# A change to a kernel

A Trainium2 kernel in Tile for eight cores. Each change is traced through the code before it is run; then its result is given, and at the end why.

## The inputs

From the reference program:

~~~python
D_MODEL = 1024
BATCH = 1
SEQ = 512
DEPTH = 2
CHUNK = 64
Q_BLOCK = 128
EPS = 1e-6
ML_HEADS = 4
ML_HD = 256
ML_W = ML_HEADS * ML_HD
ML_CONV = 4
GLA_HEADS = 4
GLA_DK = 64
GLA_DV = 128
GLA_WK = GLA_HEADS * GLA_DK
GLA_W = GLA_HEADS * GLA_DV
GLA_RANK = 16
GLA_TAU = 16.0
DSA_HEADS = 4
DSA_HD = 128
DSA_W = DSA_HEADS * DSA_HD
IDX_HEADS = 8
IDX_DIM = 64
TOPK_MAX = 256
REL_BUCKETS = 32
REL_MAX_DIST = 128
D_MIX = ML_W + GLA_W + DSA_W
COLUMN_LAYOUT = (
    ('ml_q', ML_W), ('ml_k', ML_W), ('ml_v', ML_W), ('ml_o', ML_W), ('ml_z', ML_W),
    ('ml_i', ML_HEADS), ('ml_f', ML_HEADS),
    ('gla_q', GLA_WK), ('gla_k', GLA_WK), ('gla_v', GLA_W), ('gla_a', GLA_RANK), ('gla_r', GLA_W),
    ('dsa_q', DSA_W), ('dsa_k', DSA_W), ('dsa_v', DSA_W), ('dsa_z', DSA_W),
    ('idx_q', IDX_HEADS * IDX_DIM), ('idx_k', IDX_DIM), ('idx_w', IDX_HEADS),
)
N_IN = sum(width for _, width in COLUMN_LAYOUT)
kernel_name = 'hybrid_mlstm_gla_dsa_block'
def setup_float32(seed: int = 0) -> dict:
    key = jax.random.key(0)
    ks = jax.random.split(key, 16)
    f32 = jnp.float32
    def nrm(k, shape, scale):
        return jax.random.normal(k, shape, f32) * scale
    x = nrm(ks[0], (BATCH, SEQ, D_MODEL), 1.0)
    norm_g = 1.0 + nrm(ks[1], (DEPTH, D_MODEL), 0.02)
    w_in = nrm(ks[2], (DEPTH, D_MODEL, N_IN), D_MODEL ** -0.5)
    ml_conv_w = nrm(ks[3], (DEPTH, ML_CONV, 2 * ML_W), ML_CONV ** -0.5)
    ml_conv_b = nrm(ks[4], (DEPTH, 2 * ML_W), 0.02)
    ml_b_i = nrm(ks[5], (DEPTH, ML_HEADS), 0.1)
    ml_b_f = jnp.linspace(3.0, 6.0, ML_HEADS, dtype=f32)[None, :] + nrm(ks[6], (DEPTH, ML_HEADS), 0.1)
    ml_norm_g = 1.0 + nrm(ks[7], (DEPTH, ML_W), 0.02)
    gla_w_a = nrm(ks[8], (DEPTH, GLA_RANK, GLA_WK), GLA_RANK ** -0.5)
    gla_b_a = nrm(ks[9], (DEPTH, GLA_WK), 0.02)
    gla_norm_g = 1.0 + nrm(ks[10], (DEPTH, GLA_W), 0.02)
    dsa_q_g = 1.0 + nrm(ks[11], (DEPTH, DSA_HD), 0.02)
    dsa_k_g = 1.0 + nrm(ks[12], (DEPTH, DSA_HD), 0.02)
    w_out = nrm(ks[13], (DEPTH, D_MIX, D_MODEL), D_MIX ** -0.5)
    rel_bias = nrm(ks[14], (REL_BUCKETS, DSA_HEADS), 0.2)
    return {'x': x, 'norm_g': norm_g, 'w_in': w_in, 'ml_conv_w': ml_conv_w, 'ml_conv_b': ml_conv_b,
            'ml_b_i': ml_b_i, 'ml_b_f': ml_b_f, 'ml_norm_g': ml_norm_g, 'gla_w_a': gla_w_a,
            'gla_b_a': gla_b_a, 'gla_norm_g': gla_norm_g, 'dsa_q_g': dsa_q_g, 'dsa_k_g': dsa_k_g,
            'w_out': w_out, 'rel_bias': rel_bias}
def setup_float32(seed=0):
    import zlib
    import numpy as np
    out = dict(_drawn_inputs(seed))
    spreads = {}
    factors = {'ml_conv_b': 7.647,
     'ml_b_i': 64.0,
     'ml_norm_g': 4.67,
     'gla_b_a': 8.0,
     'gla_norm_g': 7.009,
     'dsa_q_g': 8.0,
     'dsa_k_g': 8.0,
     'rel_bias': 19.316}
    for name, (base, spread) in spreads.items():
        noise = np.random.default_rng([zlib.crc32(name.encode()), seed]).standard_normal(out[name].shape)
        drawn = base * np.exp(spread * noise) if base else spread * noise
        out[name] = jnp.asarray(drawn.astype(out[name].dtype))
    for name, factor in factors.items():
        out[name] = (out[name] * factor).astype(out[name].dtype)
    return out
def setup_inputs():
    return {k: jnp.asarray(v).astype(jnp.bfloat16) for k, v in setup_float32(0).items()}
~~~

## The kernel

This version passes the check below. Parts that the changes do not touch are left out, as marked.

~~~python
import math
import numpy as np
import ml_dtypes
from concourse import mybir, bass
ACT = mybir.ActivationFunctionType
ALU = mybir.AluOpType
AX = mybir.AxisListType
bf = mybir.dt.bfloat16
f32 = mybir.dt.float32
EPS = 1e-6
G8 = [list(range(8))]
OFF = {}
# ... lines 13 to 18 left out
    OFF[_n] = _o
    _o += _w
ML = dict(q=0, k=256, v=512, o=768, z=1024, i=1280, f=1281, dk=1282, dv=1410)
GD = dict(iq=0, ik=512, iw=576, gq=584, gk=648, gv=712, gr=840, ga=968, dq=984, dz=1496)
# ... lines 23 to 53 left out
def kernel(tc, ins, outs):
    nc = tc.nc
    V, S, P, T, SY = nc.vector, nc.scalar, nc.gpsimd, nc.tensor, nc.sync
    pid = nc.partition_id()
    hd = pid % 4
# ... lines 59 to 61 left out
    c_idf = nc.inline_tensor(np.eye(128, dtype=np.float32), name="c_idf")
# ... lines 63 to 72 left out
    with tc.sbuf_pool(name="sb", bufs=1) as sp, tc.psum_pool(name="ps", bufs=1) as pp, tc.tile_pool(name="dr", bufs=1, space=bass.MemoryType.DRAM) as dp:
        def mm(shape=(128, 512)):
            return pp.tile(list(shape), f32, name="mm", tag="mm", bufs=4)
        def tp(shape=(128, 512)):
            return pp.tile(list(shape), bf, name="tp", tag="tp", bufs=2)
        def ac(shape=(128, 512)):
            return pp.tile(list(shape), f32, name="ac", tag="ac", bufs=2)
        def tpf(shape=(128, 512)):
            return pp.tile(list(shape), f32, name="tpf", tag="tp", bufs=2)
        pools = [sp]
        def st(shape, dt=f32, name=None, **kw):
            return pools[-1].tile(list(shape), dt, name=name, **kw)
        def keep(shape, dt=f32, name=None, **kw):
            return sp.tile(list(shape), dt, name=name, tag=name, **kw)
        def local(fn, nm, *a):
            with tc.sbuf_pool(name=nm, bufs=1, reuse_waits="tile") as q:
                pools.append(q)
                fn(*a)
                pools.pop()
        xs = st([128, 4, 1024], bf, "xs", tag="big")
        xv = ins["x"][0].rearrange("(n p) d -> p n d", p=128)
        idb = st([128, 128], bf, "idb")
# ... lines 95 to 122 stand in the diff
        P.memset(mhalf[:], -0.5)
        W = [st([128, 8, WCOLS], bf, f"W{l}") for l in range(2)]
        wo = [st([128, 16, 128], bf, f"wo{l}") for l in range(2)]
        ysA = st([128, 512], bf, "ysA")
        ysB = st([128, 512], bf, "ysB")
        kvs = st([128, 1024], bf, "kvs")
# ... lines 129 to 136 stand in the diff
            P.tensor_scalar(out, in_, 1.0 / n, EPS, ALU.mult, ALU.add)
            P.tensor_tensor(out=out, in0=out, in1=mhalf[: out.shape[0], : out.shape[1]], op=ALU.pow)
        rs = st([128, 4], f32, "rs")
        hrs = st([128, 4], f32, "hrs")
        rs2 = st([128, 4], f32, "rs2")
        rsh = st([128, 4], f32, "rsh")
# ... lines 143 to 193 stand in the diff
        def load(l, dst, src, n):
            wv = ins["w_in"][l].rearrange("(k p) c -> p k c", p=128)
            return W[l][:, :, dst:dst + n], wv[:, :, src]
        def ml_loads(l):
            def ld(nm):
                o, i = load(l, ML[nm], bass.ds(hd * 256 + OFF["ml_" + nm], 256), 256)
                SY.dma_start(out=o, in_=i)
            c = Ctx()
            for nm, col in (("dk", "dsa_k"), ("dv", "dsa_v")):
                o, i = load(l, ML[nm], bass.ds(hd * 128 + OFF[col], 128), 128)
# ... lines 204 to 222 stand in the diff
            SY.dma_start(out=c.g[:], in_=ins["ml_norm_g"][l][bass.ds(hd * 256, 256)].rearrange("(d p) -> p d", p=128))
            return c
        def gd_loads(l, c, part):
            def small(o, i):
                SY.dma_start(out=o, in_=i)
            def head(nm, col, n):
                o, i = load(l, GD[nm], bass.ds(hd * n + OFF[col], n), n)
# ... lines 230 to 252 left out
            else:
                for nm in ("z", "q"):
                    o, i = load(l, GD["d" + nm], slice(OFF["dsa_" + nm], OFF["dsa_" + nm] + 512), 512)
                    SY.dma_start(out=o, in_=i)
        def wo_loads(l):
            cs = bass.ds(pid * 128, 128)
            w = ins["w_out"][l]
            for a in range(2):
                SY.dma_start(out=wo[l][:, 8 * a:8 * a + 8, :], in_=w[1024 * a:1024 * a + 1024, cs].rearrange("(k p) c -> p k c", p=128))
        def proj(c, w, ct):
# ... lines 263 to 269 stand in the diff
        def ml1(l, c):
# ... lines 271 to 307 stand in the diff
            V.tensor_copy(biff[:], c.bif[:])
            c.gf = gf = st([128, 2], f32, "gf")
            V.tensor_copy(gf[:], c.g[:])
# ... lines 311 to 346 stand in the diff
                V.scalar_tensor_tensor(qk[:], th[:], 1.0, cv[:], ALU.add, ALU.mult)
                c.qk[ct] = qk
            def pa_(n):
                pa = mm()
                for k in range(8):
                    T.matmul(pa[:], lhsT=X[k][:, n * 128:(n + 1) * 128], rhs=w[:, k, 512:1024], start=k == 0, stop=k == 7)
                S.activation(c.vt[:, n, 0:256], pa[:, 0:256], ACT.Copy, scale=rs[:, n:n + 1])
                S.activation(c.to[:, n, :], pa[:, 256:512], ACT.Tanh, scale=hrs[:, n:n + 1])
# ... lines 355 to 361 left out
            def gate0():
                V.tensor_scalar(li[:], ifc[:, 0, :], biff[:, 0:1], None, ALU.add)
                V.tensor_scalar(xf[:], ifc[:, 1, :], biff[:, 1:2], None, ALU.add)
                S.activation(t1[:], xf[:], ACT.Abs)
                S.activation(t1[:], t1[:], ACT.Exp, scale=-1.0)
                S.activation(t1[:], t1[:], ACT.Ln, bias=1.0)
                lf = c.lf
                V.scalar_tensor_tensor(lf[:, 0:4], xf[:], 0.0, t1[:], ALU.min, ALU.subtract)
                V.tensor_copy(lf[:, 5:6], lf[:, 0:1])
                V.tensor_tensor(lf[:, 6:7], lf[:, 0:1], lf[:, 1:2], ALU.add)
                V.tensor_tensor(lf[:, 7:8], lf[:, 6:7], lf[:, 2:3], ALU.add)
            def gate1():
                lf = c.lf
                Fp = tpf((128, 4))
                T.matmul(Fp[:], lhsT=trif, rhs=lf[:, 0:4], start=True, stop=False)
                T.matmul(Fp[:], lhsT=onesf[:], rhs=lf[:, 4:8], start=False, stop=True)
                V.tensor_copy(Fs[:], Fp[:])
                V.tensor_tensor(a[:], li[:], Fs[:], ALU.subtract)
                V.tensor_copy(ab[:], a[:].unsqueeze(2).to_broadcast([128, 4, 128]))
            def gate2():
                Ap = tpf()
                for n in range(4):
                    T.matmul(Ap[:, n * 128:(n + 1) * 128], lhsT=ab[:, n, :], rhs=idf[:], start=True, stop=True)
                Mb = st([128, 4, 128], f32, "Mb")
                c.Mf = Mb[:].rearrange("p a b -> p (a b)")
                V.tensor_tensor_scan(c.Mf, Ap[:], zer[:].to_broadcast([128, 512]), 0.0, ALU.max, ALU.max)
                c.Md = st([128, 4, 128], f32, "Md")
                V.tensor_tensor(c.Md[:], Mb[:], mskf.unsqueeze(1).to_broadcast([128, 4, 128]), ALU.add)
                mx = st([128, 4, 128], f32, "mx")
                V.tensor_tensor(mx[:], Mb[:], idf[:].unsqueeze(1).to_broadcast([128, 4, 128]), ALU.mult)
                Mc = st([128, 4], f32, "Mc")
                V.tensor_reduce(Mc[:], mx[:], AX.X, ALU.add)
# ... lines 394 to 412 stand in the diff
            ml3(c)
        def ml_qk(c):
            c.Wt = []
            for i in range(4):
                n = 512 - 128 * i
                E = st([128, n], f32, f"E{i}", tag=f"E{i}")
                S.activation(E[:, 0:128], c.Md[:, i, :], ACT.Exp, scale=-1.0, bias=c.a[:, i:i + 1])
# ... lines 420 to 427 left out
        def ml3(c):
            Wt = c.Wt
            w4 = st([128, 4, 256], f32, "w4", tag="w4")
# ... lines 431 to 434 left out
            for n in range(4):
                ps = mm()
                for i in range(n + 1):
                    T.matmul(ps[:, 0:257], lhsT=Wt[i][:, 128 * (n - i):128 * (n - i) + 128], rhs=c.vt[:, i, 0:257], start=i == 0, stop=i == n)
# ... lines 439 to 455 stand in the diff
            V.tensor_scalar(ysB[:], pts[1][:], c.gf[:, 1:2], None, ALU.mult)
        def gd1(l, c):
# ... lines 458 to 478 stand in the diff
            S.activation(sgn[:], pw[:], ACT.Sign)
            dsg = st([128, 8, 128], bf, "dsg")
            V.tensor_tensor(dsg[:], idb[:].unsqueeze(1).to_broadcast([128, 8, 128]), sgn[:].unsqueeze(2).to_broadcast([128, 8, 128]), ALU.mult)
            iqT = st([128, 4, 128], bf, "iqT")
            for q2 in range(2):
                ps = mm((128, 256))
                for q in range(2):
                    for k in range(8):
# ... lines 487 to 492 stand in the diff
                pr = slice(64 * (h % 2), 64 * (h % 2) + 64)
                T.matmul(qs[h][:], lhsT=iqT[pr, h // 2, :], rhs=ikT[pr, :], start=True, stop=True)
                rh = st([128, 512], bf, "rh", tag="rh", bufs=4)
                if h % 2 == 0:
                    S.activation(rh[:], qs[h][:], ACT.Relu, scale=aiw[:, h:h + 1])
# ... lines 498 to 506 left out
            def vra(n, k0=0, k1=8):
                if k0 == 0:
                    vp[n] = tpf()
                for k in range(k0, k1):
                    T.matmul(vp[n][:, 0:272], lhsT=X[k][:, n * 128:(n + 1) * 128], rhs=w[:, k, GD["gv"]:GD["gv"] + 272], start=k == 0, stop=k == 7)
            def vra_out(n):
                ps = vp[n]
                S.activation(c.at[:, n, :], ps[:, 256:272], ACT.Copy, scale=rs[:, n:n + 1])
# ... lines 515 to 534 stand in the diff
            sm = st([128, 512], f32, "sm")
            q = st([128, 8], f32, "qst")
            V.scalar_tensor_tensor(sm[:], sc[:], 1.0, radm[:], ALU.mult, ALU.mult, accum_out=q[:, 0:1])
            sn = st([128, 512], f32, "sn")
            P.tensor_tensor(out=sn[:], in0=sm[:], in1=admT[:, 0:512], op=ALU.add)
# ... lines 540 to 546 left out
            V.scalar_tensor_tensor(q[:, 5:6], q[:, 4:5], rowc[:, 2:3], q[:, 1:2], ALU.mult, ALU.add)
            V.reciprocal(q[:, 7:8], q[:, 6:7])
            V.tensor_scalar(c.s[:], sn[:], q[:, 5:6], q[:, 7:8], ALU.add, ALU.mult)
        def bias_stores():
            SY.dma_start(out=scr[:].rearrange("(p f) -> p f", p=128), in_=bsb[:].rearrange("p a b -> p (a b)"))
            skew = scr[127:127 + 128 * 2559].rearrange("(p f) -> p f", f=2559)
            for h in range(4):
# ... lines 554 to 566 stand in the diff
            P.tensor_tensor(out=c.tr[:], in0=c.tr[:], in1=c.rr[:], op=ALU.mult)
            P.tensor_tensor(out=c.rr[:], in0=c.rr[:], in1=c.tr[:], op=ALU.add)
            pat = tp()
            for n in range(4):
                T.transpose(pat[0:16, n * 128:(n + 1) * 128], c.at[:, n, :], idb[:])
            aT = st([16, 512], bf, "aT")
            S.activation(aT[:], pat[0:16, :], ACT.Copy)
# ... lines 574 to 595 left out
            pq = mm()
# ... lines 597 to 646 left out
            V.tensor_tensor(qkI[:], pq[:].rearrange("p (a b) -> p a b", a=4), Ex[:], ALU.mult)
        def gd3(l, c, kvr):
            uu, pe_, gv, rr, smf, cc8, ju, qkI = c.uu, c.pe, c.gv, c.rr, c.smf, c.cc8, c.ju, c.qkI
            L = []
            def logits(h):
                ps = mm()
# ... lines 653 to 670 stand in the diff
            V.tensor_scalar(cc8[:, 2:3], cc8[:, 1:2], 7.0, None, ALU.min)
            j8 = st([128, 8], f32, "j8")
            V.scalar_tensor_tensor(j8[:], io8[:, 0:8], cc8[:, 2:3], m8[:], ALU.is_equal, ALU.mult, accum_out=cc8[:, 3:4])
            mneg = st([128, 512], bf, "mneg")
# ... lines 675 to 680 stand in the diff
            kBt = st([128, 4, 64], bf, "kBt")
            S.activation(kBt[:].rearrange("p a b -> p (a b)"), ptb[:, 0:256], ACT.Copy)
            sps = tpf()
            for n in range(3):
                T.matmul(sps[0:64, n * 128:(n + 1) * 128], lhsT=kBt[:, n, :], rhs=gv[:, n, :], start=True, stop=True)
# ... lines 686 to 692 stand in the diff
            yd = st([128, 4, 128], bf, "yd")
# ... lines 694 to 700 left out
            pts = {}
# ... lines 702 to 705 left out
            def trp(h):
                pts[h] = tp()
                for n in range(4):
                    T.transpose(pts[h][:, n * 128:(n + 1) * 128], Pm[h][:, n * 128:(n + 1) * 128], idb[:])
            def cpt(h):
                V.tensor_copy(PT[h][:], pts[h][:])
            def pv(h):
                for n in range(4):
# ... lines 714 to 728 stand in the diff
            cpt(0)
            for n in range(4):
                on = o[:, n * 128:(n + 1) * 128]
                T.matmul(on, lhsT=AT[:, n, :], rhs=gv[:, n, :], start=True, stop=n == 0)
                if n > 0:
                    T.matmul(on, lhsT=qkB[0:64, n, :], rhs=Sb[:, n - 1, :], start=False, stop=True)
# ... lines 735 to 757 left out
            for n in range(4):
                V.scalar_tensor_tensor(yg[:, n, :], o[:, n * 128:(n + 1) * 128], sso[:, n:n + 1], rr[:, n, :], ALU.mult, ALU.mult)
                T.transpose(pty[:, n * 128:(n + 1) * 128], yg[:, n, :], idb[:])
            S.activation(ysB[:], pty[:], ACT.Copy, scale=smf[:, 1:2])
        admT = st([128, 1024], bf, "admT")
        rowc = st([128, 4], f32, "rowc")
        io8 = st([128, 10], f32, "io8")
        gown = st([128, 1], bf, "gown")
# ... lines 766 to 772 stand in the diff
                if body is not None:
                    body()
                cc.wait_inc(cc.sems[0], inc, acquire=[dst[:]])
        def const_loads():
            SY.dma_start(out=trm[:], in_=c_tri[:, :])
            SY.dma_start(out=admT[:], in_=c_adm[bass.ds(hd * 128, 128), :])
            SY.dma_start(out=rowc[:], in_=c_row[bass.ds(hd * 128, 128), :])
            SY.dma_start(out=io8[:], in_=c_io[:, :])
# ... lines 781 to 788 left out
        for l in range(2):
            c = ctx[l][1]
            with tc.If(pid < 4) as cond:
                if l == 0:
                    ctx[0][0] = ml_loads(0)
                    const_loads()
                local(ml1, f"ml1_{l}", l, ctx[l][0])
# ... lines 796 to 806 stand in the diff
                    gd_loads(1, c, 3)
                with tc.manual_schedule(engines=GE):
                    local(gd1, f"gd1_{l}", l, c)
            kvr = st([128, 8, 1024], bf, "kvr", tag="big")
            def second():
                with tc.If(pid < 4) as cond:
                    if l == 0:
                        ctx[1][0] = ml_loads(1)
                    local(ml2, f"ml2_{l}", l, ctx[l][0])
                with cond.Else():
                    with tc.manual_schedule(engines=GE):
# ... lines 818 to 828 left out
            yA = st([128, 8, 512], bf, "yA", tag="yA")
            yB = st([128, 8, 512], bf, "yB", tag="yB")
            with tc.collective(replica_groups=G8, shared_outs=[yA[:], yB[:]], sems=2) as cc:
                pat_ = "R p f -> S p R f"
                ia = cc.remote_dma_broadcast_einops(yA[:], ysA[:], remote_sem=cc.sems[0], repeat=pat_)
                ib = cc.remote_dma_broadcast_einops(yB[:], ysB[:], remote_sem=cc.sems[1], repeat=pat_)
                cc.wait_inc(cc.sems[0], ia, acquire=[yA[:]])
# ... lines 836 to 841 stand in the diff
                    gd_loads(1, ctx[1][1], 1)
                wo_loads(1)
                ps = mm()
                for h in range(4):
                    T.matmul(ps[:], lhsT=wo[0][:, 2 * h, :], rhs=yA[:, h, :], start=h == 0, stop=False)
                    T.matmul(ps[:], lhsT=wo[0][:, 12 + h, :], rhs=yA[:, 4:8, h * 128:(h + 1) * 128], start=False, stop=False)
# ... lines 848 to 854 left out
                sq = st([128, 512], bf, "sq")
# ... lines 856 to 867 left out
                X = [rxx[:, k, 0:512] for k in range(8)]
                Xall = rxx[:, :, 0:512]
            else:
                pq = [mm((128, 256)) for _ in range(2)]
                for n in range(4):
                    o = pq[n // 2][:, (n % 2) * 128:(n % 2) * 128 + 128]
                    sl = slice(n * 128, (n + 1) * 128)
                    if n % 2 == 0:
                        T.matmul(pq[n // 2][:], lhsT=zerb[:, 0:128], rhs=onesb[:, 0:256], start=True, stop=False)
                    for h in range(4):
                        T.matmul(o, lhsT=yA[:, h, sl], rhs=wo[1][:, 2 * h, :], start=False, stop=False)
                        T.matmul(o, lhsT=yA[:, 4 + n, h * 128:(h + 1) * 128], rhs=wo[1][:, 12 + h, :], start=False, stop=False)
                    T.matmul(o, lhsT=x1[:, sl], rhs=idf[:], start=False, stop=False)
# ... lines 881 to 898 stand in the diff
                        )
        region.__exit__(None, None, None)
~~~

## The check

Each version is built for the chip and then run in the instruction-level simulator with its race detector on. The run must end, and the outputs must be finite and agree with the reference within bounds. A version can fail by a data race, a semaphore race, a deadlock, NaN or inf, wrong values, a read of memory that it has not written, or a refusal by the build. The simulator fills memory that was never written with NaN and refuses most reads of bytes that still belong to an earlier tile. Tile gives a tile its slot at its first write; tiles of one tag take their slots in the order in which the code first writes them, while other ready work may be reordered; a deadlock over slots is found when the kernel is built. The race detector takes semaphore waits and drains, with what follows from them, as order. Queue order serves between TensorE's matmuls and transposes, except in the row-tile case below; on another engine it does not order a compute instruction's write after an earlier compute instruction's read, whatever the distance. It also counts as data races, when nothing orders them, two engines on one PSUM bank and 32-partition quadrant, reads included; two matmuls from different row tiles of one tiling mode into one bank and quadrant; and two Pool instructions in which different Q7 cores both read or both write the same 16 partitions, the cores being counted from each operand's start partition. A wait on an engine's compute instruction covers its earlier compute instructions. Most reads of SBUF or PSUM bytes last written under another tensor's name are refused, padding included.

## Change 1, to the kernel above

~~~diff
--- before.py
+++ after.py
@@ -95,28 +95,27 @@
         S.dma_start(out=idb[:], in_=c_idb[:, :])
         for n in range(4):
             SY.dma_start(out=xs[:, n, :], in_=xv[:, n, :])
+        zer = st([128, 1], f32, "zer")
+        V.memset(zer[:], 0.0)
+        biasT = st([128, 4, 512], bf, "biasT")
+        V.memset(biasT[:, 0, :], 0.0)
+        scra = st([128, 1], f32, "scra")
+        S.activation(scra[:], zer[:], ACT.Tanh)
         ohs = st([32, 640], bf, "ohs")
         rbs = st([32, 4], bf, "rbs")
+        g0 = st([128, 8], bf, "g0")
+        idf = st([128, 128], f32, "idf")
+        S.dma_start(out=g0[:], in_=ins["norm_g"][0].rearrange("(k p) -> p k", p=128))
         S.dma_start(out=ohs[:], in_=c_oh[:, bass.ds(384 - hd * 128, 640)])
         S.dma_start(out=rbs[:], in_=ins["rel_bias"][:, :])
-        g0 = st([128, 8], bf, "g0")
-        S.dma_start(out=g0[:], in_=ins["norm_g"][0].rearrange("(k p) -> p k", p=128))
-        idf = st([128, 128], f32, "idf")
-        S.dma_start(out=idf[:], in_=c_idf[:, :])
         trm = st([128, 256], f32, "trm")
         trif, mskf = trm[:, 0:128], trm[:, 128:256]
-        biasT = st([128, 4, 512], bf, "biasT")
-        V.memset(biasT[:, 0, :], 0.0)
-        zer = st([128, 1], f32, "zer")
-        V.memset(zer[:], 0.0)
-        scra = st([128, 1], f32, "scra")
-        S.activation(scra[:], zer[:], ACT.Tanh)
         onesf = st([128, 128], f32, "onesf")
         V.memset(onesf[:], 1.0)
         onesb = st([1, 512], bf, "onesb")
-        V.memset(onesb[:], 1.0)
+        P.memset(onesb[:], 1.0)
         zerb = st([1, 128], bf, "zerb")
-        V.memset(zerb[:], 0.0)
+        P.memset(zerb[:], 0.0)
         onecol = st([128, 1], bf, "onecol")
         V.memset(onecol[:], 1.0)
         mhalf = st([128, 4], f32, "mhalf")
@@ -129,8 +128,9 @@
         P.memset(kvs[:], 0.0)
         scr = dp.tile([128 * 2560], bf, name="scr")
         g0f = st([128, 8], f32, "g0f")
-        def warm_pe(k):
-            ps = mm()
+        def warm_pe(k, ps=None):
+            if ps is None:
+                ps = mm()
             for _ in range(k):
                 T.matmul(ps[:], lhsT=biasT[:, 0, 0:128], rhs=biasT[:, 0, :], start=True, stop=True)
         def rsq(out, in_, n):
@@ -143,51 +143,51 @@
         rbc = st([128, 512], f32, "rbc")
         PE = mybir.EngineType.PE
         POOL = mybir.EngineType.Pool
+        def rs_vec():
+            V.tensor_scalar(hrs[:], rs[:], 0.5, None, ALU.mult)
+            V.tensor_tensor(rs2[:], rs[:], rs[:], ALU.mult)
+            V.tensor_scalar(rsh[:], rs2[:], 0.5, None, ALU.mult)
         def rs_small(l):
             if l == 1:
                 V.tensor_reduce(ss[:], rxx_[0][:, :, 512:520].rearrange("p r (a t) -> p t r a", a=2), AX.XY, ALU.add)
-            rsq(rs[:], ss[:], 1024.0)
-            V.tensor_scalar(hrs[:], rs[:], 0.5, None, ALU.mult)
-            V.tensor_tensor(rs2[:], rs[:], rs[:], ALU.mult)
-            V.tensor_scalar(rsh[:], rs2[:], 0.5, None, ALU.mult)
+                rsq(rs[:], ss[:], 1024.0)
+                rs_vec()
         def rs_spread(ps):
             rb4 = st([128, 4, 128], f32, "rb4")
             V.tensor_copy(rb4[:], rs[:].unsqueeze(2).to_broadcast([128, 4, 128]))
             for n in range(4):
                 T.matmul(ps[:, n * 128:(n + 1) * 128], lhsT=rb4[:, n, :], rhs=idf[:], start=True, stop=True)
-        PRE = tc.manual_schedule(engines={PE, mybir.EngineType.DVE, mybir.EngineType.Activation})
-        PRE.__enter__()
-        warm_pe(6)
         rb128 = st([32, 4, 128], bf, "rb128")
-        V.tensor_copy(rb128[:], rbs[:].unsqueeze(2).to_broadcast([32, 4, 128]))
         bsb = st([128, 4, 640], bf, "bsb", tag="yB")
         ss = st([128, 4], f32, "ss")
         sqj = st([128, 1024], bf, "sqj", tag="yA")
+        sqd = st([128, 1024], bf, "sqd", tag="tr")
+        xg0 = st([128, 8, 512], bf, "xg0", tag="X")
+        PRE = tc.manual_schedule(engines={PE, mybir.EngineType.DVE, mybir.EngineType.Activation})
+        PRE.__enter__()
+        wps = ac()
+        warm_pe(5, wps)
         def sq(n):
             S.activation(sqj[:], xs[:, n, :], ACT.Square, accum_out=ss[:, n:n + 1])
-        pr = ac()
-        for h in range(4):
-            ps = mm()
-            T.matmul(ps[:], lhsT=rb128[:, h, :], rhs=ohs[:, 0:512], start=True, stop=True)
-            S.activation(bsb[:, h, 0:512], ps[:], ACT.Copy)
-            T.matmul(pr[:, h * 128:(h + 1) * 128], lhsT=rb128[:, h, :], rhs=ohs[:, 512:640], start=True, stop=True)
-        S.activation(bsb[:, :, 512:640], pr[:].rearrange("p (a b) -> p a b", a=4), ACT.Copy)
-        V.tensor_copy(g0f[:], g0[:])
-        sq(0)
-        xg0 = st([128, 8, 512], bf, "xg0", tag="X")
-        pts = [pp.tile([128, 512], bf, name="xt", tag=tg, bufs=nb) for tg, nb in (("mm", 4),) * 4 + (("tp", 2),) * 2 + (("ac", 2),) * 2]
+        pts = [pp.tile([128, 2, 512], bf, name="xt", tag="mm", bufs=4) for _ in range(4)]
         for n in range(4):
             for k in range(8):
-                T.transpose(pts[k][:, n * 128:(n + 1) * 128], xs[:, n, k * 128:(k + 1) * 128], idb[:])
+                T.transpose(pts[k // 2][:, k % 2, n * 128:(n + 1) * 128], xs[:, n, k * 128:(k + 1) * 128], idb[:])
+            if n < 3:
+                warm_pe(2, wps)
+        sq(0)
+        sq(1)
+        V.tensor_copy(g0f[:], g0[:])
+        V.scalar_tensor_tensor(sqd[:], xs[:, 2, :], 1.0, xs[:, 2, :], ALU.mult, ALU.mult, accum_out=ss[:, 2:3])
+        sq(3)
         for k in range(8):
             if k % 3 == 1:
-                S.activation(xg0[:, k, :], pts[k][:], ACT.Copy, scale=g0f[:, k:k + 1])
+                S.activation(xg0[:, k, :], pts[k // 2][:, k % 2, :], ACT.Copy, scale=g0f[:, k:k + 1])
             else:
-                V.tensor_scalar(xg0[:, k, :], pts[k][:], g0f[:, k:k + 1], None, ALU.mult)
-        sq(1)
-        sq(2)
-        sqd = st([128, 1024], bf, "sqd", tag="tr")
-        V.scalar_tensor_tensor(sqd[:], xs[:, 3, :], 1.0, xs[:, 3, :], ALU.mult, ALU.mult, accum_out=ss[:, 3:4])
+                V.tensor_scalar(xg0[:, k, :], pts[k // 2][:, k % 2, :], g0f[:, k:k + 1], None, ALU.mult)
+        warm_pe(6, wps)
+        rsq(rs[:], ss[:], 1024.0)
+        rs_vec()
         PRE.__exit__(None, None, None)
         X = [xg0[:, k, :] for k in range(8)]
         Xall = xg0[:, :, :]
@@ -204,19 +204,21 @@
                 SY.dma_start(out=o, in_=i)
             c.cw = st([128, 4, 4], bf, f"cw{l}")
             c.cb = st([128, 4], bf, f"cb{l}")
-            ld("k")
+            if l == 0:
+                SY.dma_start(out=idf[:], in_=c_idf[:, :])
+            for m in ("i", "f"):
+                o, i = load(l, ML[m], bass.ds(hd + OFF["ml_" + m], 1), 1)
+                SY.dma_start(out=o, in_=i)
+            ld("z")
             for a in range(2):
                 SY.dma_start(out=c.cb[:, 2 * a:2 * a + 2], in_=ins["ml_conv_b"][l][bass.ds(hd * 256 + a * 1024, 256)].rearrange("(d p) -> p d", p=128))
                 for d in range(2):
                     SY.dma_start(out=c.cw[:, a * 2 + d, :], in_=ins["ml_conv_w"][l][:, bass.ds(hd * 256 + a * 1024 + d * 128, 128)].rearrange("j p -> p j"))
-            ld("q")
-            ld("z")
-            for m in ("i", "f"):
-                o, i = load(l, ML[m], bass.ds(hd + OFF["ml_" + m], 1), 1)
-                SY.dma_start(out=o, in_=i)
             c.bif = st([128, 2], bf, f"bif{l}")
             SY.dma_start(out=c.bif[:, 0:1], in_=ins["ml_b_i"][l:l + 1, bass.ds(hd, 1)].partition_broadcast(128))
             SY.dma_start(out=c.bif[:, 1:2], in_=ins["ml_b_f"][l:l + 1, bass.ds(hd, 1)].partition_broadcast(128))
+            ld("k")
+            ld("q")
             for nm in ("v", "o"):
                 ld(nm)
             c.g = st([128, 2], bf, f"mlg{l}")
@@ -263,7 +265,7 @@
             ps = mm()
             for k in range(8):
                 T.matmul(ps[:], lhsT=w[:, k, ct * 128:(ct + 1) * 128], rhs=X[k], start=k == 0, stop=k == 7)
-            pre = keep([128, 515], bf, f"pre{ct}")
+            pre = st([128, 515], bf, f"pre{ct}")
             V.memset(pre[:, 0:3], 0.0)
             V.tensor_tensor(pre[:, 3:515], ps[:], rbc[:], ALU.mult)
             c.pres[ct] = pre
@@ -271,37 +273,47 @@
             w = W[l]
             c.pres = {}
             rs_small(l)
+            c.zz = keep([128, 4, 256], f32, "zz")
+            c.ifc = keep([128, 2, 4], f32, "ifc")
+            c.dg = keep([128, 16, 128], bf, "dg")
+            cwf = st([128, 16], f32, f"cwf{l}")
+            P.tensor_copy(cwf[:], c.cw[:].rearrange("p a j -> p (a j)"))
             kf = st([128, 4, 128], f32, "kf")
             ssk = st([128, 4], f32, "ssk")
             jk = st([128, 128], bf, "jk")
             for n in range(4):
-                if n % 2 == 0:
-                    pkv = ac()
-                ps = pkv[:, (n % 2) * 256:(n % 2) * 256 + 256]
+                ps = mm((128, 256))
                 for k in range(8):
-                    T.matmul(ps, lhsT=X[k][:, n * 128:(n + 1) * 128], rhs=w[:, k, ML["dk"]:ML["dk"] + 256], start=k == 0, stop=k == 7)
+                    T.matmul(ps[:], lhsT=X[k][:, n * 128:(n + 1) * 128], rhs=w[:, k, ML["dk"]:ML["dk"] + 256], start=k == 0, stop=k == 7)
                 S.activation(jk[:], ps[:, 0:128], ACT.Square, scale=rs[:, n:n + 1], accum_out=ssk[:, n:n + 1])
                 S.activation(kf[:, n, :], ps[:, 0:128], ACT.Copy, scale=rs[:, n:n + 1])
-                S.activation(kvs[:, 512 + n * 128:640 + n * 128], ps[:, 128:256], ACT.Copy, scale=rs[:, n:n + 1])
+                V.tensor_scalar(kvs[:, 512 + n * 128:640 + n * 128], ps[:, 128:256], rs[:, n:n + 1], None, ALU.mult)
             rsq(ssk[:], ssk[:], 128.0)
             kn = st([128, 4, 128], bf, "kn")
             P.tensor_tensor(out=kn[:], in0=kf[:], in1=ssk[:].unsqueeze(2).to_broadcast([128, 4, 128]), op=ALU.mult)
-            pr = mm()
+            for a in range(16):
+                P.tensor_scalar(c.dg[:, a, :], idb[:], cwf[:, a:a + 1], None, ALU.mult)
+            def pb_(n):
+                pb = mm()
+                for k in range(8):
+                    T.matmul(pb[:, 0:258], lhsT=X[k][:, n * 128:(n + 1) * 128], rhs=w[:, k, 1024:1282], start=k == 0, stop=k == 7)
+                V.tensor_scalar(c.ifc[:, :, n], pb[:, 256:258], rs[:, n:n + 1], None, ALU.mult)
+                tz = st([128, 256], f32, "tz", tag="tz", bufs=2)
+                S.activation(tz[:], pb[:, 0:256], ACT.Tanh, scale=hrs[:, n:n + 1])
+                V.scalar_tensor_tensor(c.zz[:, n, :], tz[:], 1.0, pb[:, 0:256], ALU.add, ALU.mult)
+            pr = ac()
             rs_spread(pr)
             S.activation(rbc[:], pr[:], ACT.Copy)
-            proj(c, w, 2)
-            proj(c, w, 3)
+            pb_(0)
+            pb_(1)
+            pb_(2)
             pt = tp()
             for n in range(4):
                 T.transpose(pt[:, n * 128:(n + 1) * 128], kn[:, n, :], idb[:])
             S.activation(kvs[:, 0:512], pt[:], ACT.Copy)
+            pb_(3)
         def ml2(l, c):
             w = W[l]
-            cwf = st([128, 16], f32, f"cwf{l}")
-            V.tensor_copy(cwf[:], c.cw[:].rearrange("p a j -> p (a j)"))
-            dg = st([128, 8, 128], bf, "dg")
-            for a in range(8):
-                V.tensor_scalar(dg[:, a, :], idb[:], cwf[:, a:a + 1], None, ALU.mult)
             cbf = st([128, 4], f32, f"cbf{l}")
             V.tensor_copy(cbf[:], c.cb[:])
             biff = st([128, 2], f32, "biff")
@@ -311,36 +323,19 @@
             c.vt = st([128, 4, 258], bf, "vt")
             V.memset(c.vt[:, :, 256:258], 1.0)
             c.to = st([128, 4, 256], f32, "to")
-            c.zz = st([128, 4, 256], f32, "zz")
             c.lf = st([128, 8], f32, "lf")
             V.memset(c.lf[:, 4:5], 0.0)
-            ifc = st([128, 2, 4], f32, "ifc")
+            ifc = c.ifc
             c.qk = [None] * 4
-            def pb_(n):
-                pb = mm()
-                for k in range(8):
-                    T.matmul(pb[:, 0:258], lhsT=X[k][:, n * 128:(n + 1) * 128], rhs=w[:, k, 1024:1282], start=k == 0, stop=k == 7)
-                V.tensor_scalar(ifc[:, :, n], pb[:, 256:258], rs[:, n:n + 1], None, ALU.mult)
-                tz = st([128, 256], f32, "tz", tag="tz", bufs=2)
-                S.activation(tz[:], pb[:, 0:256], ACT.Tanh, scale=hrs[:, n:n + 1])
-                V.scalar_tensor_tensor(c.zz[:, n, :], tz[:], 1.0, pb[:, 0:256], ALU.add, ALU.mult)
             def conv_pe(ct):
                 cp = ac()
                 for j in range(4):
-                    T.matmul(cp[:], lhsT=dg[:, ct * 4 + j, :], rhs=c.pres[ct][:, j:j + 512], start=j == 0, stop=j == 3)
+                    T.matmul(cp[:], lhsT=c.dg[:, ct * 4 + j, :], rhs=c.pres[ct][:, j:j + 512], start=j == 0, stop=j == 3)
                 cv = st([128, 512], f32, "cvp", tag="cv", bufs=2)
-                S.activation(cv[:], cp[:], ACT.Identity, bias=cbf[:, ct:ct + 1])
-                th = st([128, 512], f32, "th", tag="th", bufs=2)
-                S.activation(th[:], cv[:], ACT.Tanh, scale=0.5)
-                qk = st([128, 512], bf, f"qk{ct}")
-                V.scalar_tensor_tensor(qk[:], th[:], 1.0, cv[:], ALU.add, ALU.mult)
-                c.qk[ct] = qk
-            def conv(ct):
-                pre = c.pres[ct]
-                cv = st([128, 512], f32, "cv", tag="cv", bufs=2)
-                V.tensor_scalar(cv[:], pre[:, 0:512], cwf[:, ct * 4:ct * 4 + 1], cbf[:, ct:ct + 1], ALU.mult, ALU.add)
-                for j in range(1, 4):
-                    V.scalar_tensor_tensor(cv[:], pre[:, j:j + 512], cwf[:, ct * 4 + j:ct * 4 + j + 1], cv[:], ALU.mult, ALU.add)
+                if ct % 2 == 0:
+                    S.activation(cv[:], cp[:], ACT.Identity, bias=cbf[:, ct:ct + 1])
+                else:
+                    V.tensor_scalar(cv[:], cp[:], cbf[:, ct:ct + 1], None, ALU.add)
                 th = st([128, 512], f32, "th", tag="th", bufs=2)
                 S.activation(th[:], cv[:], ACT.Tanh, scale=0.5)
                 qk = st([128, 512], bf, f"qk{ct}")
@@ -394,19 +389,19 @@
                 V.tensor_tensor(Mc[:], Mc[:], Fs[:], ALU.add)
                 c.fl = st([128, 4], f32, "fl")
                 S.activation(c.fl[:], Mc[:], ACT.Exp, scale=-1.0)
+            gate0()
+            proj(c, w, 2)
+            proj(c, w, 3)
+            gate1()
             proj(c, w, 0)
+            conv_pe(2)
+            gate2()
             proj(c, w, 1)
-            conv(2)
-            for n in range(4):
-                pb_(n)
-            gate0()
-            conv(3)
+            conv_pe(3)
+            pa_(0)
             conv_pe(0)
-            pa_(0)
+            pa_(1)
             conv_pe(1)
-            gate1()
-            pa_(1)
-            gate2()
             pa_(2)
             ml_qk(c)
             pa_(3)
@@ -439,17 +434,21 @@
                 V.tensor_copy(den[:, n:n + 1], ps[:, 256:257])
                 V.scalar_tensor_tensor(w4[:, n, :], c.to[:, n, :], 1.0, ps[:, 0:256], ALU.add, ALU.mult)
                 S.activation(junk[:], w4[:, n, :], ACT.Square, accum_out=ssr[:, n:n + 1])
+                P.tensor_tensor(out=c.zz[:, n, :], in0=c.zz[:, n, :], in1=w4[:, n, :], op=ALU.mult)
             t2 = st([128, 4], f32, "t2", tag="t2")
             V.scalar_tensor_tensor(fl[:], den[:], -1.0, fl[:], ALU.mult, ALU.max)
             V.tensor_tensor(den[:], den[:], fl[:], ALU.max)
             V.scalar_tensor_tensor(den[:], den[:], 4.0 * EPS, den[:], ALU.mult, ALU.mult)
             V.scalar_tensor_tensor(t2[:], ssr[:], 1.0 / 256.0, den[:], ALU.mult, ALU.add)
             P.tensor_tensor(out=t2[:], in0=t2[:], in1=mhalf[:], op=ALU.pow)
-            V.tensor_tensor(t2[:], t2[:], hrs[:], ALU.mult)
+            P.tensor_tensor(out=t2[:], in0=t2[:], in1=hrs[:], op=ALU.mult)
             yb = st([128, 4, 256], bf, "yb", tag="yb")
             pts = [tp(), tp()]
             for n in range(4):
-                V.scalar_tensor_tensor(yb[:, n, :], w4[:, n, :], t2[:, n:n + 1], c.zz[:, n, :], ALU.mult, ALU.mult)
+                if n % 2 == 0:
+                    V.tensor_scalar(yb[:, n, :], c.zz[:, n, :], t2[:, n:n + 1], None, ALU.mult)
+                else:
+                    S.activation(yb[:, n, :], c.zz[:, n, :], ACT.Copy, scale=t2[:, n:n + 1])
                 for d in range(2):
                     T.transpose(pts[d][:, n * 128:(n + 1) * 128], yb[:, n, d * 128:(d + 1) * 128], idb[:])
             S.activation(ysA[:], pts[0][:], ACT.Copy, scale=c.gf[:, 0:1])
@@ -458,21 +457,31 @@
             w = W[l]
             c.xo = keep([128, 8, 128], bf, "xo")
             ikk = st([128, 8, 128], bf, "ikk")
-            for a in range(2):
-                V.tensor_copy(ikk[:, :, a * 64:(a + 1) * 64], w[:, :, GD["ik"]:GD["ik"] + 64])
+            rs_small(l)
+            P.tensor_copy(ikk[:, :, 0:64], w[:, :, GD["ik"]:GD["ik"] + 64])
+            V.tensor_copy(ikk[:, :, 64:128], w[:, :, GD["ik"]:GD["ik"] + 64])
+            V.tensor_copy(c.xo[:], Xall[:, :, bass.ds(hd * 128, 128)])
+            c.ro = keep([128, 2], f32, "ro")
+            V.tensor_copy(c.ro[:, 0:1], rs[:, bass.ds(hd, 1)])
+            V.tensor_copy(c.ro[:, 1:2], hrs[:, bass.ds(hd, 1)])
+            rb4 = st([128, 4, 128], f32, "rb4")
+            V.tensor_copy(rb4[:], rs[:].unsqueeze(2).to_broadcast([128, 4, 128]))
+            if l == 0:
+                br = ac()
+                for h in range(4):
+                    ps = (tpf, tpf, ac, mm)[h]()
+                    T.matmul(ps[:], lhsT=rb128[:, h, :], rhs=ohs[:, 0:512], start=True, stop=True)
+                    S.activation(bsb[:, h, 0:512], ps[:], ACT.Copy)
+                    T.matmul(br[:, h * 128:(h + 1) * 128], lhsT=rb128[:, h, :], rhs=ohs[:, 512:640], start=True, stop=True)
+                S.activation(bsb[:, :, 512:640], br[:].rearrange("p (a b) -> p a b", a=4), ACT.Copy)
             ps = mm()
             for k in range(8):
                 T.matmul(ps[:], lhsT=ikk[:, k, :], rhs=X[k], start=k == 0, stop=k == 7)
-            V.tensor_copy(c.xo[:], Xall[:, :, bass.ds(hd * 128, 128)])
             ikT = st([128, 512], bf, "ikT")
-            S.activation(ikT[:], ps[:], ACT.Copy)
+            V.tensor_copy(ikT[:], ps[:])
             pw = ac((128, 8))
             for k in range(8):
                 T.matmul(pw[:], lhsT=c.xo[:, k, :], rhs=w[:, k, GD["iw"]:GD["iw"] + 8], start=k == 0, stop=k == 7)
-            rs_small(l)
-            c.ro = keep([128, 2], f32, "ro")
-            V.tensor_copy(c.ro[:, 0:1], rs[:, bass.ds(hd, 1)])
-            V.tensor_copy(c.ro[:, 1:2], hrs[:, bass.ds(hd, 1)])
             aiw = st([128, 8], f32, "aiw")
             sgn = st([128, 8], bf, "sgn")
             S.activation(aiw[:], pw[:], ACT.Abs)
@@ -487,6 +496,11 @@
                         o = GD["iq"] + (q2 * 2 + q) * 128
                         T.matmul(ps[:, q * 128:(q + 1) * 128], lhsT=w[:, k, o:o + 128], rhs=c.xo[:, k, :], start=k == 0, stop=k == 7)
                 S.activation(iqT[:, 2 * q2:2 * q2 + 2, :].rearrange("p a b -> p (a b)"), ps[:], ACT.Copy)
+            pr = ac()
+            for n in range(4):
+                T.matmul(pr[:, n * 128:(n + 1) * 128], lhsT=rb4[:, n, :], rhs=idf[:], start=True, stop=True)
+            radm = st([128, 512], f32, "radm")
+            V.tensor_tensor(radm[:], pr[:], admT[:, 512:1024], ALU.mult)
             qs, rhs_, vp = {}, {}, {}
             def score(h):
                 qs[h] = mm()
@@ -515,20 +529,19 @@
                 S.activation(c.gv[:, n, :], ps[:, 0:128], ACT.Copy, scale=rs2[:, n:n + 1])
                 S.activation(c.tr[:, n, :], ps[:, 128:256], ACT.Tanh, scale=hrs[:, n:n + 1])
                 S.activation(c.rr[:, n, :], ps[:, 128:256], ACT.Copy)
-            pr = ac()
-            rb4 = st([128, 4, 128], f32, "rb4")
-            V.tensor_copy(rb4[:], rs[:].unsqueeze(2).to_broadcast([128, 4, 128]))
             for h in range(3):
                 score(h)
-            for n in range(4):
-                T.matmul(pr[:, n * 128:(n + 1) * 128], lhsT=rb4[:, n, :], rhs=idf[:], start=True, stop=True)
             sc = ac()
-            radm = st([128, 512], f32, "radm")
             for h in range(8):
                 accum(h)
                 if h + 3 < 8:
                     score(h + 3)
-            V.tensor_tensor(radm[:], pr[:], admT[:, 512:1024], ALU.mult)
+            c.smf = smf = keep([128, 4], f32, "smf")
+            c.gqk = gqk = keep([128, 1], f32, "gqk")
+            c.nba = nba = keep([128, 1], f32, "nba")
+            P.tensor_copy(smf[:], c.small[:])
+            P.tensor_scalar(gqk[:], smf[:, 2:3], smf[:, 3:4], 128.0 ** -0.5, ALU.mult, ALU.mult)
+            P.tensor_scalar(nba[:], smf[:, 0:1], -1.0, None, ALU.mult)
             for n in range(4):
                 vra(n)
                 vra_out(n)
@@ -554,13 +567,7 @@
                 SY.dma_start(out=biasT[:, h, :], in_=skew[:, h * 640:h * 640 + 512])
         def gd2(l, c):
             w = W[l]
-            smf = keep([128, 4], f32, "smf")
-            P.tensor_copy(smf[:], c.small[:])
-            gqk = st([128, 1], f32, "gqk")
-            P.tensor_scalar(gqk[:], smf[:, 2:3], smf[:, 3:4], 128.0 ** -0.5, ALU.mult, ALU.mult)
-            nba = st([128, 1], f32, "nba")
-            P.tensor_scalar(nba[:], smf[:, 0:1], -1.0, None, ALU.mult)
-            c.smf = smf
+            smf, gqk, nba = c.smf, c.gqk, c.nba
             s = c.s
             c.uu = uu = keep([128, 512], f32, "uu")
             P.tensor_scalar(uu[:], s[:], -1.0, 2.0 ** NR + 1.0, ALU.mult, ALU.add)
@@ -653,18 +660,15 @@
                 L.append(ps)
                 T.matmul(ps[:], lhsT=c.qT[:, h, :], rhs=kvr[:, h, 0:512], start=True, stop=False)
                 T.matmul(ps[:], lhsT=idb[:], rhs=biasT[:, h, :], start=False, stop=False)
-            logits(0)
+            for h in range(3):
+                logits(h)
             pk = tpf()
             T.matmul(pk[0:64, :], lhsT=idb[64:128, 64:128], rhs=qkI[64:128, :, :], start=True, stop=True)
             qkB = st([128, 4, 128], bf, "qkB")
             P.tensor_tensor(out=qkB[:], in0=qkI[:], in1=pe_[:, 0, :].unsqueeze(2).to_broadcast([128, 4, 128]), op=ALU.mult)
             kI = st([64, 4, 128], bf, "kI")
             S.activation(kI[:].rearrange("p a b -> p (a b)"), pk[0:64, :], ACT.Copy)
-            for h in range(1, 4):
-                logits(h)
-            A = ac()
-            for n in range(4):
-                T.matmul(A[:, n * 128:(n + 1) * 128], lhsT=kI[:, n, :], rhs=qkI[0:64, n, :], start=True, stop=True)
+            logits(3)
             V.tensor_scalar(cc8[:, 1:2], cc8[:, 0:1], 128.0, 0.0, ALU.subtract, ALU.max)
             m8 = st([128, 8], f32, "m8")
             V.max(m8[:], ju[:])
@@ -675,6 +679,9 @@
             V.tensor_scalar(mneg[:], uu[:], cc8[:, 3:4], NEG, ALU.is_gt, ALU.mult)
             for h in range(4):
                 T.matmul(L[h][:], lhsT=idb[:], rhs=mneg[:], start=False, stop=True)
+            A = ac()
+            for n in range(4):
+                T.matmul(A[:, n * 128:(n + 1) * 128], lhsT=kI[:, n, :], rhs=qkI[0:64, n, :], start=True, stop=True)
             ptb = tp()
             for n in range(4):
                 T.transpose(ptb[:, n * 64:(n + 1) * 64], qkB[64:128, n, :], idb[64:128, 64:128])
@@ -686,7 +693,7 @@
             Sf = st([64, 3, 128], f32, "Sf")
             S.activation(Sf[:].rearrange("p a b -> p (a b)"), sps[0:64, 0:384], ACT.Copy)
             AT = st([128, 4, 128], bf, "AT")
-            V.tensor_tensor(AT[:], A[:].rearrange("p (a b) -> p a b", a=4), trif.unsqueeze(1).to_broadcast([128, 4, 128]), ALU.mult)
+            ATop = lambda: V.tensor_tensor(AT[:], A[:].rearrange("p (a b) -> p a b", a=4), trif.unsqueeze(1).to_broadcast([128, 4, 128]), ALU.mult)
             nmx = st([128, 4], f32, "nmx")
             smx = st([128, 4], f32, "smx")
             cf = st([128, 4], f32, "cf")
@@ -714,15 +721,16 @@
                     T.matmul(po[:, h * 128:(h + 1) * 128], lhsT=PT[h][:, n * 128:(n + 1) * 128], rhs=kvr[:, h, 512 + n * 128:640 + n * 128], start=n == 0, stop=n == 3)
             def sqo(n):
                 S.activation(jg[:], o[:, n * 128:(n + 1) * 128], ACT.Square, scale=rs[:, n:n + 1], accum_out=sso[:, n:n + 1])
+            Sb = st([64, 3, 128], bf, "Sb")
+            P.scalar_tensor_tensor(Sf[:, 1, :], Sf[:, 0, :], pe_[0:64, 1, 1:2], Sf[:, 1, :], ALU.mult, ALU.add)
+            P.scalar_tensor_tensor(Sf[:, 2, :], Sf[:, 1, :], pe_[0:64, 1, 2:3], Sf[:, 2, :], ALU.mult, ALU.add)
+            P.tensor_copy(Sb[:], Sf[:])
             mx(0)
             ex(0)
+            ATop()
             mx(1)
             ex(1)
-            V.scalar_tensor_tensor(Sf[:, 1, :], Sf[:, 0, :], pe_[0:64, 1, 1:2], Sf[:, 1, :], ALU.mult, ALU.add)
             mx(2)
-            V.scalar_tensor_tensor(Sf[:, 2, :], Sf[:, 1, :], pe_[0:64, 1, 2:3], Sf[:, 2, :], ALU.mult, ALU.add)
-            Sb = st([64, 3, 128], bf, "Sb")
-            S.activation(Sb[:].rearrange("p a b -> p (a b)"), Sf[:].rearrange("p a b -> p (a b)"), ACT.Copy)
             trp(0)
             ex(2)
             mx(3)
@@ -766,7 +774,8 @@
         gownf = st([128, 1], f32, "gownf")
         x1 = st([128, 512], f32, "x1")
         xsl = st([128, 4, 128], bf, "xsl")
-        V.tensor_copy(xsl[:], xs[:, :, bass.ds(pid * 128, 128)])
+        P.tensor_copy(xsl[:], xs[:, :, bass.ds(pid * 128, 128)])
+        P.tensor_copy(rb128[:], rbs[:].unsqueeze(2).to_broadcast([32, 4, 128]))
         def gather(dst, src, body=None):
             with tc.collective(replica_groups=G8, shared_outs=[dst[:]], sems=1) as cc:
                 inc = cc.remote_dma_broadcast_einops(dst[:], src, remote_sem=cc.sems[0], repeat="R p f -> S p R f")
@@ -796,11 +805,12 @@
             with cond.Else():
                 if l == 0:
                     gd_loads(0, c, 0)
+                    SY.dma_start(out=idf[:], in_=c_idf[:, :])
+                    const_loads()
                     gd_loads(0, c, 1)
-                    const_loads()
                     gd_loads(0, c, 2)
+                    gd_loads(0, c, 3)
                     bias_stores()
-                    gd_loads(0, c, 3)
                 else:
                     after(rxx_[0])
                     gd_loads(1, c, 2)
@@ -836,6 +846,7 @@
                 cc.wait_inc(cc.sems[1], ib, acquire=[yB[:]])
             if l == 0:
                 V.tensor_copy(gownf[:], gown[:])
+            warm_pe(12)
             if l == 0:
                 with tc.If(pid >= 4):
                     after(yB)
@@ -881,18 +892,24 @@
                 warm_pe(4)
                 ob = st([128, 512], bf, "ob")
                 fo = st([128, 4, 8, 128], bf, "fo", tag="big")
+                fin = [st([128, 8, 256], bf, f"fin{q}", tag=("yA", "yB")[q]) for q in range(2)]
+                with tc.collective(replica_groups=G8, shared_outs=[fin[0][:], fin[1][:]], sems=2) as cc:
+                    incs = []
+                    for q in range(2):
+                        for n in (2 * q, 2 * q + 1):
+                            o = pq[q][:, (n % 2) * 128:(n % 2) * 128 + 128]
+                            sl = slice(n * 128, (n + 1) * 128)
+                            for h in range(4):
+                                T.matmul(o, lhsT=yB[:, h, sl], rhs=wo[1][:, 2 * h + 1, :], start=False, stop=False)
+                                T.matmul(o, lhsT=yB[:, 4 + h, sl], rhs=wo[1][:, 8 + h, :], start=False, stop=h == 3 and n % 2 == 1)
+                        V.tensor_copy(ob[:, q * 256:(q + 1) * 256], pq[q][:])
+                    for q in range(2):
+                        incs.append(cc.remote_dma_broadcast_einops(fin[q][:], ob[:, q * 256:(q + 1) * 256], remote_sem=cc.sems[q], repeat="R p f -> S p R f"))
+                    for q in range(2):
+                        cc.wait_inc(cc.sems[q], incs[q], acquire=[fin[q][:]])
                 for q in range(2):
                     for n in (2 * q, 2 * q + 1):
-                        o = pq[q][:, (n % 2) * 128:(n % 2) * 128 + 128]
-                        sl = slice(n * 128, (n + 1) * 128)
-                        for h in range(4):
-                            T.matmul(o, lhsT=yB[:, h, sl], rhs=wo[1][:, 2 * h + 1, :], start=False, stop=False)
-                            T.matmul(o, lhsT=yB[:, 4 + h, sl], rhs=wo[1][:, 8 + h, :], start=False, stop=h == 3 and n % 2 == 1)
-                    V.tensor_copy(ob[:, q * 256:(q + 1) * 256], pq[q][:])
-                    fin = st([128, 8, 256], bf, f"fin{q}", tag=("yA", "yB")[q])
-                    gather(fin, ob[:, q * 256:(q + 1) * 256])
-                    for n in (2 * q, 2 * q + 1):
-                        V.tensor_copy(fo[:, n], fin[:, :, (n % 2) * 128:(n % 2) * 128 + 128])
+                        V.tensor_copy(fo[:, n], fin[q][:, :, (n % 2) * 128:(n % 2) * 128 + 128])
                         (SY if n % 2 == 0 else S).dma_start(
                             out=outs[0][0, n * 128:(n + 1) * 128, :],
                             in_=fo[:, n].rearrange("p r c -> p (r c)"),
~~~

### Trace

1. The diff, hunk by hunk:
   - Setup: `zer`, `biasT`, `scra`, `g0` move up. The `idf` DMA leaves. `onesb` and `zerb` memsets go to Pool.
   - `warm_pe` takes an optional PSUM tile.
   - PRE: `rb128` copy and the four `bsb` matmul/evacuation rounds leave. `pts` becomes four `[128, 2, 512]` bf16 tiles of tag `mm`. `rsq` and `rs_vec` for layer 0 enter.
   - `ml_loads`: `idf` DMA for l=0; reordered loads.
   - `proj`: `pre` becomes local.
   - `ml1`/`ml2`: `zz`, `ifc`, `dg` become kept tiles, `pb_` moves to `ml1`, `conv` is dropped.
   - `ml3`: Pool product into `c.zz`.
   - `gd1`: `bsb` production for l=0, earlier `rs`, `radm`, `smf`, `gqk`, `nba`.
   - `gd2`/`gd3`: reuse of those, reordered logits, `A`, `Sf`, `Sb`.
   - `xsl` and `rb128` copied on Pool.
   - Else branch: `idf`, `const_loads`, `gd_loads` reordered, `bias_stores()` last of the loads.
   - `warm_pe(12)` after the y collective.
   - Tail: two `fin` tiles in one collective.

2. PRE banks. `pts` tile: 2 × 512 × 2 bytes = 2048 bytes, one bank. Four use the four `mm` slots, and `wps = ac()` uses one of two `ac` slots. For k=0, Vector reads `pts[0][:, 0]` and for k=1 ScalarE reads `pts[0][:, 1]`, the same bank. Is that a bank collision? Both are accesses of one tile, and Tile orders two engines on one bank of one tensor. The transposes are bf16, 512 elements per half, even runs on 4-byte boundaries, and never accumulate, which the Trainium skill's PSUM page allows. This closes.

3. `rs` for layer 0. `ss` columns: `sq(0)`, `sq(1)`, Vector column 2, `sq(3)`; all four are written before `rsq(rs[:], ss[:], 1024.0)`. `mhalf` is written by `P.memset(mhalf[:], -0.5)` earlier. `rs_small(0)` then does nothing, and `rs_vec()` has already produced `hrs`, `rs2`, `rsh`. Closes.

4. `idf`. Who writes it before its readers? For pid < 4, `ml_loads(0)` holds `SY.dma_start(out=idf[:], in_=c_idf[:, :])` and runs before `ml1`, whose `rs_spread` reads it. For pid ≥ 4 the Else branch has the same DMA before `gd1`. Every core loads it once. Closes.

5. `c.dg`. `cwf` is copied on Pool from `c.cw`, loaded in `ml_loads`; then `a` runs 0 to 15, each writing `c.dg[:, a, :]`, a `[128,128]` bf16 slice from `idb` and scalar `cwf[:, a:a + 1]`, all SBUF, legal for Pool. `conv_pe(2)` reads indices 8 to 11 and `conv_pe(3)` 12 to 15. All are written. `pre2` and `pre3` are made by `proj(c, w, 2)` and `proj(c, w, 3)` ahead of those. Closes.

6. `ml3` algebra. Before: w4·t2·zz. After: `c.zz = c.zz * w4`, then times `t2[:, n]` on Vector or ScalarE. Same product. `c.zz` is rewritten after `pb_` in `ml1` of each layer. Closes.

7. `bsb`, the moved block. Who writes it now? The PRE lines `S.activation(bsb[:, h, 0:512], ps[:], ACT.Copy)` and `S.activation(bsb[:, :, 512:640], ...)` are removed, and the only new writers stand in `gd1` under `if l == 0:`. Who reads it? `bias_stores`: `SY.dma_start(out=scr[:].rearrange("(p f) -> p f", p=128), in_=bsb[:].rearrange("p a b -> p (a b)"))`.
   Where is it called? In the Else branch for l = 0: `gd_loads(0, c, 3)`, then `bias_stores()`, and only after that `with tc.manual_schedule(engines=GE): local(gd1, f"gd1_{l}", l, c)`.
   Tracing that on core 4: the DMA of all 128 × 2560 bf16 of `bsb` to `scr` is recorded first; then `gd1(0)` records the eight rb128 matmuls and five activations into `bsb`.

8. Can dependency tracking turn this round? Tile tracks read-after-write from accesses in code order, so a read recorded before every write depends on none of them. The later activations would instead be writes after that read and would wait for it. The manual schedule covers only the `gd1` call and cannot put its ScalarE writes ahead of a DMA that they must follow.
   Does another tensor fill the bytes? `bsb` has tag `"yB"`; the `yB` tile and `fin[1]` come later in the code. No printed line memsets `bsb`. So its first recorded access is a read with no earlier write; no slot has been taken by a write at that point. The bytes are unwritten memory under any placement. This finding stands for cores 4 to 7 and for every schedule.

9. Consequence further on: `scr` would receive those bytes, the skewed loads would fill `biasT` from them, and `logits(h)` adds `biasT[:, h, :]` through `idb`. Had the read been allowed, NaN would enter the logits. The refusal of the read comes before that.

10. `gd1` PSUM slots for l=0. `br` takes one `ac`, h=0 and 1 take the two `tp` slots, h=2 the other `ac`, h=3 an `mm`. `pw = ac(...)` waits for the h=2 or `br` evacuation, which precedes it in ScalarE order. No cycle. `rb128` is written by `P.tensor_copy(rb128[:], ...)` before the layer loop. Closes.

11. `c.small` in `gd1`: `P.tensor_copy(smf[:], c.small[:])` follows `gd_loads` parts 2 and 3 in both layers. The lines that load `c.small` are left out, but l=0 calls all parts 0 to 3 before `gd1`.

12. `gd3`: `Sf[:, 1, :]` and `Sf[:, 2, :]` are chained on Pool on 64 partitions, SBUF only, and Tile supplies the waits. `ATop` reads `A` and precedes the `AT` matmuls. Closes.

13. Tail: `fin[1]` takes tag `"yB"` while the matmuls inside the collective still read `yB`. Could the collective's readiness wait on those matmuls? The matmuls need `yB`, `wo` and `pq`, not `fin`, so the printed data dependencies form no cycle. How the builder places the collective's entry, and what the left-out `region` covers, is not printed. This remains a lesser question, and it comes after layer 0's `bias_stores()`.

14. Weighing: the certain fault is step 7. `bsb` is stored to `scr` ahead of its only writers, on cores 4 to 7, in layer 0. It is met before NaN can spread. The forecast is a read of memory that was never written; the builder may be the one to report it, but the nature of the fault is the same.

Verdict before the run: it reads memory that it has not written, or goes out of bounds (chance of passing: 3 in 100).

### Result

The version was refused by the build.

~~~text
ValueError: I-1190: Engine Pool is invalid for TensorScalarPtr instruction. Must be DVE. A scalar_tensor_tensor runs only on the Vector engine (DVE), and the compiler refuses the program. Use nc.vector.scalar_tensor_tensor
~~~

## Trying a fix

The message says that a `scalar_tensor_tensor` was issued on Pool and that this instruction runs only on DVE. The change moved the two carries into `Sf[:, 1, :]` and `Sf[:, 2, :]` in `gd3` from `V` to `P`; step 12 passed them after checking only memory and waits. No other printed line issues this instruction on Pool. A repair must return the two carries to `V`; their place before `P.tensor_copy(Sb[:], Sf[:])` can stay. The refusal hid the fault of steps 7 and 8: `bias_stores()` reads `bsb` before `gd1` makes its only writes. It has to be called after `gd1` in layer 0's Else arm, which leaves the bias matmuls where the change put them.

~~~diff
--- before.py
+++ after.py
@@ -723,6 +723,6 @@
                 S.activation(jg[:], o[:, n * 128:(n + 1) * 128], ACT.Square, scale=rs[:, n:n + 1], accum_out=sso[:, n:n + 1])
             Sb = st([64, 3, 128], bf, "Sb")
-            P.scalar_tensor_tensor(Sf[:, 1, :], Sf[:, 0, :], pe_[0:64, 1, 1:2], Sf[:, 1, :], ALU.mult, ALU.add)
-            P.scalar_tensor_tensor(Sf[:, 2, :], Sf[:, 1, :], pe_[0:64, 1, 2:3], Sf[:, 2, :], ALU.mult, ALU.add)
+            V.scalar_tensor_tensor(Sf[:, 1, :], Sf[:, 0, :], pe_[0:64, 1, 1:2], Sf[:, 1, :], ALU.mult, ALU.add)
+            V.scalar_tensor_tensor(Sf[:, 2, :], Sf[:, 1, :], pe_[0:64, 1, 2:3], Sf[:, 2, :], ALU.mult, ALU.add)
             P.tensor_copy(Sb[:], Sf[:])
             mx(0)
@@ -811,5 +811,4 @@
                     gd_loads(0, c, 2)
                     gd_loads(0, c, 3)
-                    bias_stores()
                 else:
                     after(rxx_[0])
@@ -818,4 +817,6 @@
                 with tc.manual_schedule(engines=GE):
                     local(gd1, f"gd1_{l}", l, c)
+                if l == 0:
+                    bias_stores()
             kvr = st([128, 8, 1024], bf, "kvr", tag="big")
             def second():
~~~

The carries return to the engine that ran them before, with the same operands, and the store of `bsb` now follows all five activations that fill it, ahead of `gd3`'s reads of `biasT`. The main risk left is the tail: `fin[1]` wants the slot of `yB` while matmuls inside the same collective still read `yB`. The larger kept tiles may also press on SBUF space. Together these leave the run only slightly better than even. Chance of passing: 54 in 100.

The patched version passed the check.

The run bears out the patch as a whole: it cures the refused instruction and the early read of `bsb`, though the patched version was not run on a chip. It gives up the move of the two carries to Pool. The section said that a repair must return them to `V`, which is too strict: `P.tensor_scalar` and `P.tensor_tensor` could likely have kept them on Pool. The feared clash over `fin[1]` and `yB` in the tail did not show.

## Why change 1 failed

The rule that decides the case comes from the message: `scalar_tensor_tensor` runs only on the Vector engine. Before the change the two carries were issued as `V.scalar_tensor_tensor`, which kept them legal.

The second fault was never reported by a run. Its rule is that a read takes only what was written earlier in the code; before the change the PRE block filled `bsb` ahead of the layer loop, so `bias_stores()` could precede `gd1`.

On a chip. The build refuses this version, so no program exists and nothing reaches a chip.

The trace in hindsight. Step 12 went wrong. It noted that `Sf[:, 1, :]` and `Sf[:, 2, :]` "are chained on Pool on 64 partitions, SBUF only", and closed on memory and waits. It never tested the instruction against the engine. The diff shows `V.` turn to `P.` on a `scalar_tensor_tensor`, while the other Pool arithmetic that the diff shows is `tensor_scalar`, `tensor_tensor` or `tensor_copy`. That contrast called for the question before the run.

Step 7's finding stands in the printed code: `bias_stores()` reads `bsb` before `gd1` writes it. Step 14 let it decide the forecast because it ranked no build refusal ahead of it.

To carry over. When a change moves an instruction from Vector to Pool, check that Pool accepts that very instruction as well as its operands' memory; here `scalar_tensor_tensor` is refused on Pool, while `tensor_scalar` and `tensor_tensor` are accepted.
